# A change to a kernel

A Trainium2 kernel in raw Bass. Each change is traced through the code before it is run; then its result is given, and at the end why.

## The inputs

From the reference program:

~~~python
D_MODEL = 1024
BATCH = 1
SEQ = 256
DEPTH = 1
N_MIXERS = 2
N_ATTN_LAYERS = (DEPTH + N_MIXERS - 1) // N_MIXERS
N_FOURIER_LAYERS = DEPTH // N_MIXERS
N_DIFF_HEADS = 8
DIFF_HEAD_DIM = D_MODEL // N_DIFF_HEADS // 2
DIFF_V_DIM = 2 * DIFF_HEAD_DIM
Q_BLOCK = 128
N_FOURIER_GROUPS = 4
FOURIER_GROUP_DIM = D_MODEL // N_FOURIER_GROUPS
N_EXPERT_GROUPS = 4
EXPERTS_PER_GROUP = 4
N_EXPERTS = N_EXPERT_GROUPS * EXPERTS_PER_GROUP
EXPERT_TOP_K = 2
D_EXPERT = D_MODEL // 2
N_ADA = 6
ADA_INIT_SCALE = 0.5
EPS = 1e-6
N_ATTN_HEADS = 8
ATTN_HEAD_DIM = 64
KV_LATENT = 256
N_IDX_HEADS = 8
IDX_HEAD_DIM = 32
TOPK_MAX = 256
N_RWKV_HEADS = 8
RWKV_HEAD_DIM = 64
DECAY_LORA = 64
AAA_LORA = 64
GATE_LORA = 160
N_GROUPS = 4
EXPERTS_PER_GROUP_2 = 8
N_EXPERTS_2 = N_GROUPS * EXPERTS_PER_GROUP_2
D_EXPERT_2 = 512
TOP_K_EXPERTS = 2
NORM_EPS = 1e-6
GN_EPS = 64e-5
ATTN_W = N_ATTN_HEADS * ATTN_HEAD_DIM
RWKV_W = N_RWKV_HEADS * RWKV_HEAD_DIM
IDX_Q_W = N_IDX_HEADS * IDX_HEAD_DIM
def setup_inputs(seed=0):
    out = dict(first_inputs(seed))
    for name, value in second_inputs(seed + 1).items():
        if name != "x":
            out[name + "_2"] = value
    return out
def setup_inputs(seed=0):
    import zlib
    import numpy as np
    out = dict(_drawn_inputs(seed))
    spreads = {}
    factors = {'norm_mix': 6.666,
     'norm_ffn': 4.158,
     'attn_lam_q1': 3.155,
     'attn_lam_k1': 102.712,
     'attn_lam_q2': 6.639,
     'attn_lam_k2': 8.0,
     'attn_subln': 4.716,
     'router_group_b': 8.0,
     'router_expert_b': 7.964,
     'mix_norm_g_2': 4.313,
     'kv_norm_g_2': 28.621,
     'q_norm_g_2': 30.375,
     'k_norm_g_2': 32.938,
     'rwkv_w2_2': 5.41,
     'rwkv_a0_2': 7.459,
     'rwkv_k_k_2': 200.0,
     'rwkv_k_a_2': 8.0,
     'rwkv_ln_w_2': 200.0,
     'rwkv_ln_b_2': 197.439,
     'moe_norm_g_2': 14.388,
     'router_expert_bias_2': 32.474,
     'rwkv_w0_2': 2.686}
    for name, (base, spread) in spreads.items():
        noise = np.random.default_rng([zlib.crc32(name.encode()), seed]).standard_normal(out[name].shape)
        drawn = base * np.exp(spread * noise) if base else spread * noise
        out[name] = __import__('jax').numpy.asarray(drawn.astype(out[name].dtype))
    for name, factor in factors.items():
        out[name] = (out[name] * factor).astype(out[name].dtype)
    return out
~~~

## The kernel

This version passes the check below. Parts that the changes do not touch are left out, as marked.

~~~python
import math
from contextlib import ExitStack
import numpy as np
import concourse.bass as bass
from concourse import mybir
F32 = mybir.dt.float32
I32 = mybir.dt.int32
ALU = mybir.AluOpType
ACT = mybir.ActivationFunctionType
X = mybir.AxisListType.X
P = 128
S = 256
D = 1024
NT = S // P
KC = D // P
EPS = 1e-6
CELL = 4096
# ... lines 18 to 32 left out
def build(nc, inp, out, debug=None, until=99):
    ctx = ExitStack()
    with ctx:
# ... lines 36 to 38 left out
        def sem(name):
            if name not in sems:
                sems[name] = nc.alloc_semaphore(name)
            return sems[name]
# ... lines 43 to 59 left out
        v_step = chain(nc.vector, "v_chain")
# ... lines 61 to 64 left out
        tmp = sb("tmp", CELL)
        x_sb = sb("x_sb", NT * D)
        xn_sb = sb("xn_sb", NT * D)
        hT_sb = sb("hT_sb", KC * S)
        gate_rows = sb("gate_rows", 2 * D)
        ident = sb("ident", P)
        ones = sb("ones", P)
        before = sb("before", P)
# ... lines 73 to 78 left out
        modc = sb("modc", 4 * KC)
        small = sb("small", 64)
# ... lines 81 to 89 left out
        ps = [ctx.enter_context(nc.psum_tensor(f"ps{i}", [P, 512], F32)) for i in range(8)]
        x3 = x_sb[:, :].rearrange("p (t d) -> p t d", t=NT)
        xn3 = xn_sb[:, :].rearrange("p (t d) -> p t d", t=NT)
        hT = hT_sb[:, :].rearrange("p (c s) -> p c s", c=KC)
        g_b = gate_rows[:, :].rearrange("p (g d) -> p g d", g=2)
# ... lines 95 to 102 left out
        rowsA = tmp[:, 0:P]
        rowsC = tmp[0:16, 2 * P:3 * P]
# ... lines 105 to 108 left out
        PERM_COLS = ["norm_ffn", "ada_b_3", "ada_b_4", "moe_norm_g_2", "ada_b_2_3", "ada_b_2_4"]
        def colP(name):
            i = PERM_COLS.index(name)
            return colsP[:, i * KC:(i + 1) * KC]
        def load_perm(sp):
            vectors = (inp["norm_ffn"][0], inp["ada_b"][0, 3 * D:4 * D], inp["ada_b"][0, 4 * D:5 * D],
                       inp["moe_norm_g_2"][0], inp["ada_b_2"][0, 3 * D:4 * D], inp["ada_b_2"][0, 4 * D:5 * D])
# ... lines 116 to 119 left out
        lam = small[:, 0:8]
        N_ADA_P = 24
        FIRST_ADA = 8
        FIRST_COLS = 1
        def ada_source(w, m, kk):
            return w[2 * kk * P:(2 * kk + 2) * P, m * D:(m + 1) * D].rearrange("(k p) n -> p k n", p=P)
# ... lines 126 to 136 left out
        def load_ada(sp, pieces_):
            for i in pieces_:
                if ada_earlier(i):
                    sp.wait_ge(sem(f"ada_used{ada_turn(i)}"), ada_earlier(i))
                if i < FIRST_ADA:
                    sp.dma_start(first_slot(i), inp["ada_w"][0][i * P:(i + 1) * P, 0:2 * D]).then_inc(sem(f"ada_loaded{i}"), 16)
# ... lines 143 to 147 left out
        def ada_op(v, i, h):
            m, k = i // 4, 2 * (i % 4) + h
            a = acc[:, m * D:(m + 1) * D]
# ... lines 151 to 166 left out
        def load_ada2(sp, k):
# ... lines 168 to 170 left out
            sp.dma_start(ada2_at(k), inp["ada_w_2"][0][k * P:(k + 1) * P, 2 * D:6 * D]).then_inc(sem(f"ada2_loaded{k % 2}"), 16)
        def ada2_ready(eng, k):
            eng.wait_ge(sem(f"ada2_loaded{k % 2}"), 16 * (k // 2 + 1))
        def sum_ada2_cols(v, k):
            ada2_ready(v, k)
            w, s = ada2_at(k)[:, D:3 * D], cond[:, KC + k:KC + k + 1]
            if k == 0:
                ins = v.tensor_scalar(xn_sb[:, :], w, s, None, ALU.mult)
            else:
                v.wait_ge(sem("ada2_cols_summed"), k)
                ins = v.scalar_tensor_tensor(xn_sb[:, :], w, s, xn_sb[:, :], ALU.mult, ALU.add)
            ins.then_inc(sem("ada2_cols_summed"), 1)
        def sum_ada2_rows(v, k):
            ada2_ready(v, k)
            w, s = ada2_at(k).rearrange("p (m n) -> p m n", m=4)[:, 0:4:3, :], cond[:, KC + k:KC + k + 1]
            if k == 0:
                ins = v.tensor_scalar(g_b, w, s, None, ALU.mult)
            else:
                v.wait_ge(sem("ada2_rows_summed"), k)
                ins = v.scalar_tensor_tensor(g_b, w, s, g_b, ALU.mult, ALU.add)
            ins.then_inc(sem("ada2_rows_summed"), 1)
        def load_gate_bias(sp, i, dst):
            m = (2, 5)[i]
            sp.dma_start(dst, inp["ada_b_2"][0:1, m * D:(m + 1) * D]).then_inc(sem(f"g2_bias{i}"), 16)
        def gate_row2(pe, i, bank, bias):
            n = i % 2 * 512
            pe.wait_ge(sem(f"g2_bias{i // 2}"), 16)
            pe.matmul(bank[:, :], ones[:, :], g_b[:, i // 2, n:n + 512], start=True, stop=False)
            pe.matmul(bank[:, :], ones[0:1, :], bias[0:1, n:n + 512], start=False, stop=True).then_inc(sem("g2_psum"), 1)
        def gate_out2(act, i, bank):
            act.wait_ge(sem("g2_psum"), i + 1)
            act.activation(g_b[:, i // 2, i % 2 * 512:(i % 2 + 1) * 512], bank[:, :], ACT.Copy).then_inc(sem("g2_out"), 1)
        def mod_columns2(pe, n):
            vec = xn_sb[:, n * D:(n + 1) * D].rearrange("p (q c) -> p c q", c=KC)
            for c in range(KC):
                last = pe.matmul(ps[0][:, c:c + 1], vec[:, c, :], ones[:, 0:1], start=True, stop=True)
            last.then_inc(sem("modc2_psum"), 1)
        def ada_wait(eng, n):
            last = {}
            for i in range(n):
# ... lines 211 to 223 stand in the diff
            i = 4 * m + 3
            eng.wait_ge(sem(f"ada_used{ada_turn(i)}"), ada_earlier(i) + 1)
# ... lines 226 to 231 left out
        def ada_rows(pe, m, bank0, name):
            for n in range(2):
                last = pe.matmul(ps[bank0 + n][:, :], ones[:, :], acc[:, m * D + n * 512:m * D + (n + 1) * 512],
                                 start=True, stop=True)
            last.then_inc(sem(name), 1)
# ... lines 237 to 274 stand in the diff
            o = (c % 2) * S
# ... lines 276 to 281 stand in the diff
                v.tensor_scalar(dst, src, scale, shift, ALU.mult, ALU.add).then_inc(sem("hT_done_v"), 1)
        def hT_scalar(act, n):
            act.wait_ge(sem("modc_ready"), (1, 2, 3, 4)[n])
            for c in HT_SCALAR:
                act.wait_ge(sem("hT_psum"), 4 * n + c // 2 + 1)
# ... lines 287 to 289 left out
            eng.wait_ge(sem("hT_done_v"), 4 * n + len([x for x in HT_VECTOR if x <= c]))
# ... lines 291 to 295 left out
        def router_w(ne):
            w = router_width(ne)
            return tmp[:, 2048:2048 + KC * w].rearrange("p (c n) -> p c n", c=KC)
        part_logits = tmp[:, 3072:3072 + S]
        def router_pick(pool, ne):
            w = router_width(ne)
            p_step(pool.tensor_copy(unused[:, 0:4 + ne], ident[:, 0:4 + ne]))
            for j in range(1, P // w):
                ins = pool.tensor_tensor(unused[:, 0:4 + ne], unused[:, 0:4 + ne], ident[:, j * w:j * w + 4 + ne], ALU.add)
# ... lines 305 to 339 left out
        def start_sync(sp):
# ... lines 341 to 344 left out
            sp.dma_start(x3, inp["x"][0].rearrange("(t p) d -> p t d", p=P)).then_inc(sem("x_loaded"), 16)
# ... lines 346 to 371 left out
        def start_pool(pool):
            p_step(pool.memset(ident[:, :], 0.0))
            pool.affine_select(out=ident[:, :], in_=ident[:, :], compare_op=ALU.not_equal, fill=1.0, base=0,
                               pattern=[[-1, P]], channel_multiplier=1).then_inc(sem("ident"), 1)
# ... lines 376 to 380 left out
            p_step(pool.affine_select(out=before[:, :], in_=ones[:, :], compare_op=ALU.is_gt, fill=0.0, base=0,
# ... lines 382 to 386 left out
        def start_tensor(pe):
            pe.wait_ge(sem("ident"), 1)
            pe.wait_ge(sem("c_loaded"), 32)
            pe.transpose(ps[2][:, 0:16], rowsC, ident[0:16, 0:16]).then_inc(sem("c_psum"), 1)
# ... lines 391 to 397 stand in the diff
            pe.transpose(ps[0][:, 0:P], rowsA, ident[:, :]).then_inc(sem("colsA_psum"), 1)
            for k in range(6, 8):
                sum_first(pe, k)
            pe.wait_ge(sem("rows_0"), 1)
            for c in range(4):
                last = pe.transpose(ps[3][:, c * P:(c + 1) * P], rows_0[:, c * P:(c + 1) * P], ident[:, :])
            last.then_inc(sem("modc_psum"), 1)
        def start_scalar(act):
            act.wait_ge(sem("c_psum"), 1)
            act.activation(cond[:, :], ps[2][:, 0:16], ACT.Sigmoid).then_inc(sem("sig_c"), 1)
            rms_scalar(act, 0, xn_sb, ("x_loaded", 16, 16))
            act.wait_ge(sem("ada_used7"), 1)
            act.activation(rows_0, ps[1][:, :], ACT.Copy).then_inc(sem("rows_0"), 1)
# ... lines 411 to 417 stand in the diff
        U = H * NT
        qkT = tmp[:, :].rearrange("p (w h s) -> p w h s", w=2, h=H)
        v3 = xn3
# ... lines 421 to 423 left out
        aT = acc[:, 1536:2048].rearrange("p (b n) -> p b n", b=2)
        o_heads = side[:, 6144:8192]
# ... lines 426 to 432 stand in the diff
                return a.rearrange("p (j c) -> p j c", j=2) if len(ps_shift.shape) == 3 else a
            shift, scale = modc[:, vec_shift:vec_shift + KC], modc[:, vec_scale:vec_scale + KC]
            v_step(v.tensor_tensor(shaped(shift), ps_shift, shaped(ada_shift), ALU.add))
            v_step(v.tensor_tensor(shaped(scale), ps_scale, shaped(ada_scale), ALU.add))
            v.scalar_tensor_tensor(scale, scale, 1.0, norm_col, ALU.add, ALU.mult).then_inc(sem("modc_ready"), 1)
            v.wait_ge(sem("modc_ready"), count)
        def per_head(at, hs):
            return st_a[:, at:at + U].rearrange("p (t h) -> p t h", t=NT)[:, :, hs]
        def head_root(act, n, hs):
            act.wait_ge(sem("o_ms"), n + 1)
            act.activation(per_head(208, hs), per_head(224, hs), ACT.Sqrt).then_inc(sem("o_root"), 1)
        def norm_heads(v, n, hs):
            v.wait_ge(sem("o_sq"), U if n else U - 2)
            v.tensor_scalar(per_head(224, hs), per_head(128, hs), 1.0 / P, EPS, ALU.mult, ALU.add).then_inc(sem("o_ms"), 1)
            v.wait_ge(sem("o_root"), n + 1)
            v_step(v.reciprocal(per_head(240, hs), per_head(208, hs)))
# ... lines 449 to 453 left out
        def gate_add(v, i, bank0):
            v.wait_ge(sem("gb_loaded"), 32)
            v.wait_ge(sem("g_psum"), i + 1)
            for n in range(2):
                a = g_b[:, i, n * 512:(n + 1) * 512]
                ins = v.tensor_tensor(a, ps[bank0 + n][:, :], a, ALU.add)
            ins.then_inc(sem("g_out"), 1)
        if True:
            def attention_sync(sp):
# ... lines 463 to 469 left out
                for i, m in enumerate((2, 5)):
                    sp.dma_start(g_b[:, i, :], inp["ada_b"][0:1, m * D:(m + 1) * D].broadcast_to((P, D))).then_inc(
                        sem("gb_loaded"), 16)
                load_ada(sp, range(12, 24))
                sp.wait_ge(sem("v_psum"), H // 2)
                sp.dma_start(cell(4), w_cols(inp["attn_w_out"][0], 0, 512)).then_inc(sem("wo1_loaded0"), 16)
                load_expert(sp, 0, (0, 2))
                sp.wait_ge(sem("v_psum"), H)
# ... lines 478 to 484 left out
            def attention_tensor(pe):
# ... lines 486 to 508 left out
                def scores(u):
# ... lines 510 to 512 left out
                    if u >= 2:
                        pe.wait_ge(sem("att_biased"), u - 1)
# ... lines 515 to 518 left out
                def turn(u):
# ... lines 520 to 522 left out
                    for k in range(2):
                        last = pe.transpose(ps[4][:, k * P:(k + 1) * P], sS[:, u % 3, k * P:(k + 1) * P], ident[:, :])
# ... lines 525 to 536 left out
                def rows_b():
                    pe.wait_ge(sem("rowsB_loaded"), 16 * N_ROWS_B)
                    pe.transpose(ps[5][:, 0:P], rowsB, ident[:, :]).then_inc(sem("colsB_psum"), 1)
                for h in range(H):
                    a, b = 2 * h - 2, 2 * h - 1
                    if h < H:
# ... lines 543 to 545 left out
                    if h < H:
# ... lines 547 to 564 left out
                scores(U - 2)
                scores(U - 1)
                vec_ready(pe, 2)
# ... lines 568 to 574 stand in the diff
            def attention_scalar(act):
                hT_scalar(act, 0)
# ... lines 577 to 585 left out
                def square(u):
                    h, t = u // NT, u % NT
                    act.wait_ge(sem("att_o"), u + 1)
                    if u:
                        act.wait_ge(sem("o_sq"), u)
                    act.activation(unused[:, :], o3[:, t, h * P:(h + 1) * P], ACT.Square,
                                   accum_out=st_a[:, 128 + t * H + h:129 + t * H + h]).then_inc(sem("o_sq"), 1)
                for h in range(H + 1):
# ... lines 594 to 600 left out
                    if h == H:
                        load_sqrt(act, 0)
                    if h >= 2:
                        square(a - 2)
                        square(b - 2)
                    if h == H:
                        head_root(act, 0, slice(0, H - 1))
                    if h < H:
# ... lines 609 to 614 left out
                    if h < H:
# ... lines 616 to 618 left out
                square(U - 2)
                square(U - 1)
                head_root(act, 1, slice(H - 1, H))
            def attention_vector(v):
                v.wait_ge(sem("modc_psum"), FIRST_COLS)
                turned = ps[3][:, :].rearrange("p (c j r) -> p j c r", c=4, j=4)[:, :, :, 0]
                fill_modc(v, 1, 0, KC, turned[:, 0:2, :], turned[:, 2:4, :],
# ... lines 626 to 645 left out
                def first(u):
# ... lines 647 to 653 left out
                    ins.then_inc(sem("att_biased"), 1)
                    v.wait_ge(sem("att_biased"), u + 1)
# ... lines 656 to 659 left out
                def second(u):
# ... lines 661 to 663 left out
                    v_step(v.reciprocal(r, st_a[:, 4 * u + 2:4 * u + 4]))
# ... lines 665 to 672 left out
                for h in range(H + 1):
                    a, b = 2 * h - 2, 2 * h - 1
                    todo = [(i, k) for i in range(ada_at[h], ada_at[h + 1]) for k in range(2)]
                    def fill(n):
                        for _ in range(min(n, len(todo))):
                            ada_op(v, *todo.pop(0))
                    if h == 0:
# ... lines 680 to 686 stand in the diff
                        second(a)
                        second(b)
                        if h == H:
                            gate_add(v, 0, 6)
                            norm_heads(v, 0, slice(0, H - 1))
                        fill(2)
                        third(a)
                        fill(2)
                        third(b)
                    fill(2 * 3)
# ... lines 697 to 699 left out
        def load_router(sp, k, wg, we, bg, be):
# ... lines 701 to 705 left out
            if bg is not None:
                sp.dma_start(tmp[:, 2560:2560 + NG], bg.broadcast_to((P, NG))).then_inc(sem(f"router{k}"), 16)
            sp.dma_start(tmp[:, 2560 + NG:2560 + NG + ne], be.broadcast_to((P, ne))).then_inc(sem(f"router{k}"), 16)
        oT = hT
        def residual(v, g, i, name):
            t, n = g // 2, g % 2
            v.wait_ge(sem(name), g + 1)
            y = tmp[:, g * 512:(g + 1) * 512]
            v_step(v.tensor_tensor(y, ps[g][:, :], g_b[:, i, n * 512:(n + 1) * 512], ALU.mult))
            xs = x3[:, t, n * 512:(n + 1) * 512]
            v.tensor_tensor(xs, xs, y, ALU.add).then_inc(sem(name + "_x"), 1)
# ... lines 717 to 719 left out
        def output_sync(sp):
            load_router(sp, 0, inp["router_group_w"][0], inp["router_expert_w"][0].rearrange("d g e -> d (g e)"),
                        inp["router_group_b"], inp["router_expert_b"].rearrange("a g e -> a (g e)"))
            sp.wait_ge(sem("y1"), 4)
            load_expert(sp, 0, (4, 5))
        def output_pool(pool):
            pool.wait_ge(sem("att_scores"), U)
            clear_router(pool, 0, 16)
            pool.wait_ge(sem("o_sq"), U)
            router_pick(pool, 16)
        def output_tensor(pe):
            pe.wait_ge(sem("g_out"), 1)
            for n, step in enumerate(OT_STEPS):
                if n == 0:
                    pe.wait_ge(sem("o_normed"), 1)
                if step == (0, 1):
                    pe.wait_ge(sem("att_o"), U)
# ... lines 737 to 739 left out
                for c in step:
                    for t in range(NT):
                        o = (c % 2) * S + t * P
                        last = pe.transpose(ps[4 + c // 2][:, o:o + P], o3[:, t, c * P:(c + 1) * P], ident[:, :])
                last.then_inc(sem("oT_psum"), 1)
# ... lines 745 to 750 stand in the diff
                    if g == 0:
                        done = [x for x in OT_ORDER[:i + 1] if (x in OT_SCALAR) == (c in OT_SCALAR)]
                        pe.wait_ge(sem("oT_done_a" if c in OT_SCALAR else "oT_done_v"), len(done))
# ... lines 754 to 763 stand in the diff
            pe.wait_ge(sem("y1_x"), 4)
            ada_rows(pe, 5, 2, "g_psum")
        def output_scalar(act):
            for step in OT_STEPS:
                if step[0] in OT_SCALAR:
                    act.wait_ge(sem("oT_psum"), OT_STEPS.index(step) + 1)
# ... lines 770 to 776 stand in the diff
            norm_heads(v, 1, slice(H - 1, H))
            for step in OT_STEPS:
                if step[0] not in OT_SCALAR:
                    v.wait_ge(sem("oT_psum"), OT_STEPS.index(step) + 1)
# ... lines 781 to 792 stand in the diff
        Q_TAB = QROUNDS * NE_MAX + 4
        QUAD_TABLES = [acc[:, i * NT * Q_TAB:(i + 1) * NT * Q_TAB].rearrange("p (t n) -> p t n", t=NT) for i in range(3)]
# ... lines 795 to 809 left out
        def spare(e):
            return acc[:, 2048 + e * 2048:4096 + e * 2048] if e < 2 else tmp[:, 1792:3840]
# ... lines 812 to 814 left out
        def quad_slots(v, out_, tab, col):
            pos = QUAD_TABLES[0]
            for e in range(4):
                es = slice(e * QSLOTS, (e + 1) * QSLOTS)
                for t in range(NT):
                    p1, m1 = [a[:, t, col + e:col + e + 1] if isinstance(col, int) else a[:, t, bass.ds(col + e, 1)]
                              for a in (pos, tab)]
                    last = v.tensor_scalar(out_[:, t, es], slot_ids[:, 0:QSLOTS], p1, m1, ALU.is_equal, ALU.mult)
            return last
        quad_oh = tmp[:, 1024:1280].rearrange("p (t n) -> p t n", t=NT)
        def route(k, ne, has_bg):
# ... lines 826 to 828 left out
            bias = tmp[:, 2560:2560 + NR]
# ... lines 830 to 833 left out
            def t2(*dims):
                n = int(np.prod(dims))
                a = tmp[:, at[0]:at[0] + n]
# ... lines 837 to 851 left out
            if True:
                def route_pool(pool):
                    pool.iota(prio, pattern=[[-1, 8]], base=8, channel_multiplier=0,
                              allow_small_or_imprecise_dtypes=True).then_inc(sem("prio"), 1)
                    pool.memset(acc[:, 0:2 * D], 0.0)
# ... lines 857 to 869 left out
                def route_vector(v):
# ... lines 871 to 899 left out
                    v_step(v.reciprocal(gw, zs))
                    v.wait_ge(sem("d12_exp"), k + 1)
                    v_step(v.tensor_scalar(w1, d12, 1.0, None, ALU.add))
                    v_step(v.reciprocal(w1, w1))
# ... lines 904 to 934 left out
        def experts_quads(afterwards):
# ... lines 936 to 1065 left out
            def quads_scalar(act):
# ... lines 1067 to 1081 left out
                for h in range(2):
                    act.wait_ge(sem("q_y_done"), 2 * h + 2)
                    act.activation(x3[:, 1, h * 512:(h + 1) * 512], y_ps[2 + h][:, :], ACT.Copy).then_inc(sem("x_last1"), 1)
            def quads_vector(v):
                v.wait_ge(sem("g2_out"), 4)
                rounds = count_rounds(v)
                with v.Fori(0, rounds * NQ) as it:
# ... lines 1089 to 1100 left out
                    v.tensor_tensor(outb[:, 0:512], out_ps[0][:, :], g_b[:, 1, 0:512], ALU.mult).then_inc(sem("q_out0_done"), 1)
                    v.wait_ge(sem("q_used"), 6 * it + 6)
                    v.tensor_tensor(outb[:, 512:1024], out_ps[1][:, :], g_b[:, 1, 512:1024], ALU.mult).then_inc(
                        sem("q_out1_done"), 1)
                for h in range(2):
                    v.wait_ge(sem("q_y_done"), 2 * h + 1)
                    v.tensor_copy(x3[:, 0, h * 512:(h + 1) * 512], y_ps[h][:, :]).then_inc(sem("x_last0"), 1)
            return quads_sync, quads_tensor, quads_scalar, quads_vector
        def route_quads():
# ... lines 1110 to 1133 left out
            if True:
# ... lines 1135 to 1158 left out
                def route_vector(v):
# ... lines 1160 to 1215 left out
                    quad_slots(v, tmp[:, 1280:1536].rearrange("p (t n) -> p t n", t=NT), gate, 0).then_inc(sem("q_oh_done"), 1)
            return route_pool, route_tensor, route_scalar, route_vector
        def experts(k, ne, sides=None, afterwards=None, ahead=True):
# ... lines 1219 to 1263 left out
            with nc.Block() as block:
# ... lines 1265 to 1384 left out
                def _(v):
# ... lines 1386 to 1431 left out
                    for g in range(5):
                        if g < 4:
                            t, h = g // 2, g % 2
                            v.wait_ge(sem("y_done" + n), t + 1)
                            v.tensor_tensor(y_of(g), y_ps[g][:, :], g_b[:, 1, h * 512:(h + 1) * 512], ALU.mult).then_inc(
# ... lines 1437 to 1442 left out
        def ada2_side(eng, it):
            ws, a = acc[:, 2 * D:4 * D], acc[:, 0:2 * D]
            if eng is nc.sync:
                if not isinstance(it, int) or it:
                    eng.wait_ge(sem("ada2_row_used"), it)
                eng.dma_start(ws, inp["ada_w_2"][0][bass.ds(it * P, P), 0:2 * D]).then_inc(sem("ada2_row_loaded"), 16)
# ... lines 1449 to 1452 left out
        def after_first(sp, last_pair):
            sp.dma_start(g_b[:, 0, :], inp["norm_final"].rearrange("(a n) -> a n", a=1).broadcast_to((P, D))).then_inc(
# ... lines 1455 to 1582 left out
        def head_norm(v, sq, st, act_sem, who, a):
            v.wait_ge(sem(act_sem), at(who + "_sq"))
            v_step(v.tensor_reduce(st6[:, st:st + 16], sq.rearrange("p (g d) -> p g d", d=64), X, ALU.add))
            v.tensor_scalar(st6[:, st:st + 16], st6[:, st:st + 16], 1.0 / 64, EPS, ALU.mult, ALU.add).then_inc(sem("norm_vec"), 1)
            v.wait_ge(sem(act_sem), at(who + "_root"))
            v_step(v.reciprocal(st6[:, st:st + 16], st6[:, st + 16:st + 32]))
            g = a.rearrange("p (g d) -> p g d", d=64)
            v.tensor_tensor(g, g, st6[:, st:st + 16].unsqueeze(2).broadcast_to((P, 16, 64)), ALU.mult).then_inc(sem("norm_vec"), 1)
        q_tok = tmp[:, 0:1024].rearrange("p (t d) -> p t d", t=NT)
        kvl = tmp[:, 1024:1536].rearrange("p (t d) -> p t d", t=NT)
        qiT = tmp[:, 1536:2048].rearrange("p (c s) -> p c s", c=2)
        kiT = tmp[:, 2048:2304]
        wi_w = tmp[:, 3008:3072].rearrange("p (c n) -> p c n", c=KC)
        krep = tmp[:, 3072:4096].rearrange("p (c n) -> p c n", c=KC)
        w_idx = small[:, 24:40]
        omm = small[:, 40:55]
# ... lines 1599 to 1605 left out
        if True:
# ... lines 1607 to 1630 left out
            def project_pool(pool):
                pool.memset(mixed[:, 14, :], 0.0).then_inc(sem("mixed_zero"), 1)
                pool.wait_ge(sem("mixed_zero"), 1)
                for m in (M_STRICT, M_INCL, M_16, M_OFF, M_16L, chunk_of):
                    p_step(pool.memset(m, 0.0 if m is M_OFF else 1.0))
                def block_mask(m, size, upper, strict):
                    v3_ = m.rearrange("p (b n) -> p b n", n=size)
                    s_ = 1 if upper else -1
                    p_step(pool.affine_select(out=v3_, in_=v3_, compare_op=ALU.is_gt if strict else ALU.is_ge, fill=0.0,
                                              base=0, pattern=[[s_ * size, P // size], [s_, size]], channel_multiplier=-s_))
                    p_step(pool.affine_select(out=v3_, in_=v3_, compare_op=ALU.is_ge, fill=0.0, base=0,
                                              pattern=[[-size, P // size], [0, size]], channel_multiplier=1))
                    p_step(pool.affine_select(out=v3_, in_=v3_, compare_op=ALU.is_gt, fill=0.0, base=size,
# ... lines 1644 to 1649 left out
                p_step(pool.affine_select(out=chunk_of, in_=chunk_of, compare_op=ALU.is_ge, fill=0.0, base=0,
                                          pattern=[[-32, 4]], channel_multiplier=1))
                p_step(pool.affine_select(out=chunk_of, in_=chunk_of, compare_op=ALU.is_gt, fill=0.0, base=32,
                                          pattern=[[32, 4]], channel_multiplier=-1))
# ... lines 1654 to 1661 stand in the diff
                        p2_ready(pe, 0)
                    for c in range(KC):
# ... lines 1664 to 1692 left out
                    shifted_product(pe, m)
                for m in range(4, SHIFT_NOW):
# ... lines 1695 to 1701 stand in the diff
                    act.activation(q_tok[:, t, :], ps[t][:, :], ACT.Copy).then_inc(sem("pj_out"), 1)
                act.wait_ge(sem("pj_psum"), at("pj_kv", 1))
                act.activation(tmp[:, 1024:1536], ps[2][:, :], ACT.Copy).then_inc(sem("pj_out"), 1)
                act.wait_ge(sem("pj_out"), at("pj_q_out", 2))
                act.activation(acc[:, 4096:5120], tmp[:, 0:1024], ACT.Square).then_inc(sem("pj_out"), 1)
# ... lines 1707 to 1711 left out
                act.activation(st6[:, 4:6], st6[:, 2:4], ACT.Sqrt).then_inc(sem("pj_out"), 1)
                act.wait_ge(sem("norm_vec"), at("q_ms", 1))
                act.activation(st6[:, 32:48], st6[:, 16:32], ACT.Sqrt).then_inc(sem("pj_out"), 1)
                act.wait_ge(sem("pj_psum"), at("pj_qi", 1))
                act.activation(tmp[:, 1536:2048], ps[3][:, :], ACT.Copy).then_inc(sem("pj_out"), 1)
# ... lines 1717 to 1724 left out
                    shifted_own(act, m)
                for m in range(4, SHIFT_NOW):
# ... lines 1727 to 1736 stand in the diff
                for k in range(4):
                    sum_ada2_rows(v, k)
                    sum_ada2_cols(v, k)
                v.wait_ge(sem("pj_out"), at("lat_sq", 2))
                v.tensor_scalar(st6[:, 2:4], st6[:, 0:2], 1.0 / S, EPS, ALU.mult, ALU.add).then_inc(sem("norm_vec"), 1)
                v.wait_ge(sem("pj_out"), at("lat_root", 1))
                v_step(v.reciprocal(st6[:, 6:8], st6[:, 4:6]))
                v.tensor_tensor(kvl, kvl, st6[:, 6:8].unsqueeze(2).broadcast_to((P, NT, S)), ALU.mult).then_inc(sem("norm_vec"), 1)
                head_norm(v, acc[:, 4096:5120], 16, "pj_out", "q", tmp[:, 0:1024])
# ... lines 1746 to 1773 left out
        if True:
# ... lines 1775 to 1781 left out
            def sparse_pool(pool):
# ... lines 1783 to 1786 left out
                for t in range(NT):
                    pool.wait_ge(sem("idx_score"), t + 1)
                    pool.affine_select(out=work[:, t, :], in_=work[:, t, :], compare_op=ALU.is_ge, fill=-BIG, base=t * P,
                                       pattern=[[-1, S]], channel_multiplier=1).then_inc(sem("idx_causal"), 1)
                for t in range(NT):
                    ins = pool.affine_select(out=dst2[:, t, :], in_=dst2[:, t, :], compare_op=ALU.is_ge, fill=1.0e32, base=t * P,
                                             pattern=[[-1, S]], channel_multiplier=1)
                ins.then_inc(sem("dst2"), 1)
            def sparse_tensor(pe):
                pe.wait_ge(sem("idx_relu"), 16)
                pe.wait_ge(sem("norm_vec"), at("lat_normed", 1))
                for c in range(2):
                    for t in range(NT):
                        last = pe.transpose(ps[2][:, c * S + t * P:c * S + (t + 1) * P], kvl[:, t, c * P:(c + 1) * P], ident[:, :])
                last.then_inc(sem("turn_psum"), 1)
                pe.wait_ge(sem("norm_vec"), at("q_normed", 1))
                for c in range(4):
                    for t in range(NT):
                        last = pe.transpose(ps[c // 2][:, (c % 2) * S + t * P:(c % 2) * S + (t + 1) * P],
                                            q_tok[:, t, c * P:(c + 1) * P], ident[:, :])
# ... lines 1807 to 1821 left out
                for c in range(4):
                    for t in range(NT):
                        last = pe.transpose(ps[c // 2][:, (c % 2) * S + t * P:(c % 2) * S + (t + 1) * P],
                                            k_tok[:, t, c * P:(c + 1) * P], ident[:, :])
# ... lines 1826 to 1836 left out
                def turn(u):
# ... lines 1838 to 1842 left out
                    for k in range(2):
                        last = pe.transpose(ps[4 + u % 2][:, k * P:(k + 1) * P], ee[:, u % 2, k * P:(k + 1) * P], ident[:, :])
# ... lines 1845 to 1877 left out
            def sparse_scalar(act):
# ... lines 1879 to 1889 left out
                act.activation(st6[:, 64:80], st6[:, 48:64], ACT.Sqrt).then_inc(sem("k_act"), 1)
# ... lines 1891 to 2145 left out
        if True:
# ... lines 2147 to 2162 left out
            def recur_pool(pool):
                pool.wait_ge(sem("prep_act"), at("tok_out", 3))
                cm = chunk_of.unsqueeze(2).broadcast_to((P, 4, 64))
                for u in range(16):
# ... lines 2167 to 2172 left out
                    pool.memset(small[:, 60:61], 0.0).then_inc(sem("i_spread"), 1)
                    pool.wait_ge(sem("i_spread"), u + 1)
            def recur_tensor(pe):
# ... lines 2176 to 2200 left out
                def steps(u):
# ... lines 2202 to 2239 left out
                    def turned():
                        pe.wait_ge(sem("i_gh"), 2 * u + 1)
                        pe.matmul(ps[B][js, 0:P], mat(b, UH)[:, 64:P], ident[:, :], start=True, stop=True).then_inc(sem("i_sol"), 1)
# ... lines 2243 to 2306 left out
            def recur_vector(v):
                def steps(u):
                    h, t, js, q, b = inst(u)
                    B = 4 * b
                    def first():
# ... lines 2312 to 2314 left out
                        v.tensor_tensor(mat(b, PTA), mat(b, QTA), ident[:, :], ALU.add).then_inc(sem(f"i_q{b}"), 1)
# ... lines 2316 to 2337 left out
                    def maps():
                        v.wait_ge(sem("i_maps"), u + 1)
                        v.tensor_tensor(MT[js, q, 4 * t:4 * t + 4, :], ps[B + 2][js, 0:S].rearrange("p (c d) -> p c d", c=4),
                                        ident[js, js].unsqueeze(1).broadcast_to((64, 4, 64)), ALU.add).then_inc(sem("i_mdone"), 1)
# ... lines 2342 to 2353 left out
        if True:
# ... lines 2355 to 2359 left out
            def scan_tensor(pe):
# ... lines 2361 to 2408 left out
                for t in range(NT):
# ... lines 2410 to 2413 left out
                    for c in range(4):
                        last = pe.transpose(ps[6 + c // 2][:, (c % 2) * S + t * P:(c % 2) * S + (t + 1) * P],
                                            y_flat[:, t, c * P:(c + 1) * P], ident[:, :])
# ... lines 2417 to 2419 left out
            def scan_scalar(act):
                load_sqrt(act, 3)
                for t in range(NT):
# ... lines 2423 to 2425 left out
                    act.activation(st7[:, 8 * t:8 * t + 8], st7[:, 8 * t:8 * t + 8], ACT.Sqrt).then_inc(sem("y_root"), 1)
                for i in range(2):
                    gate_out2(act, i, ps[i])
            def scan_vector(v):
# ... lines 2430 to 2470 left out
                def divide(t):
# ... lines 2472 to 2476 left out
                    v_step(v.reciprocal(m, m))
# ... lines 2478 to 2493 left out
                v.wait_ge(sem("modc2_psum"), 1)
                v.tensor_tensor(modc[:, 3 * KC:4 * KC], ps[0][:, 0:KC], colP("ada_b_2_3"), ALU.add).then_inc(sem("modc2_out"), 1)
        mrg = acc[:, 2048:4096].rearrange("p (c s) -> p c s", c=8)
        mrg_half = acc[:, 0:2048].rearrange("p (c s) -> p c s", c=8)
        if True:
            def merge_sync(sp):
# ... lines 2500 to 2507 left out
                sp.wait_ge(sem("y3"), 4)
                load_group(sp, 0, 2)
                load_group(sp, 0, 3)
            def merge_tensor(pe):
# ... lines 2512 to 2523 left out
                for g in range(4):
# ... lines 2525 to 2527 left out
                    for c in range(KC):
# ... lines 2529 to 2543 stand in the diff
                pool.wait_ge(sem("y_psum"), 2)
                clear_router(pool, 1, NE_MAX)
                router_pick(pool, NE_MAX)
            def merge_vector(v):
                for m in range(8):
                    v.wait_ge(sem("branch"), m + 1)
                    y, h_, g_ = [a.rearrange("p (t n) -> p t n", t=NT) for a in
                                 (ps[4 + m % 4][:, 0:S], mrg_half[:, m, :], mrg[:, m, :])]
# ... lines 2552 to 2564 stand in the diff
                sp.wait_ge(sem(f"x_last{t}"), 2)
                sp.dma_start(out[0, t * P:(t + 1) * P, :], x3[:, t, :]).then_inc(sem("stored"), 16)
# ... lines 2567 to 2618 left out
OUT_SHAPE = (1, S, D)
# ... lines 2620 to 2634 left out
~~~

## The check

Each version is built for the chip and then run in the instruction-level simulator with its race detector on. The run must end, and the outputs must be finite and agree with the reference within bounds. A version can fail by a data race, a semaphore race, a deadlock, NaN or inf, wrong values, a read of memory that it has not written, or a refusal by the build. The simulator fills memory that was never written with NaN and refuses most reads of bytes that still belong to an earlier tile.

## Change 1, to the kernel above

~~~diff
--- before.py
+++ after.py
@@ -211,13 +211,13 @@
                 last[ada_turn(i)] = ada_earlier(i) + 1
             for slot, uses in last.items():
                 eng.wait_ge(sem(f"ada_used{slot}"), uses)
-        def ada_columns(pe, vecs, bank, name, chunks=None, perm=False):
+        def ada_columns(pe, vecs, out_, name, chunks=None, perm=False):
             for n, m in enumerate(vecs):
                 for j in range(KC):
                     if chunks is None or n * KC + j in chunks:
                         vec = acc[:, m * D:(m + 1) * D]
                         vec = vec.rearrange("p (q c) -> p c q" if perm else "p (c q) -> p c q", c=KC)
-                        last = pe.matmul(ps[bank][:, n * KC + j:n * KC + j + 1], vec[:, j, :],
+                        last = pe.matmul(out_[:, n * KC + j:n * KC + j + 1], vec[:, j, :],
                                          ones[:, 0:1], start=True, stop=True)
             last.then_inc(sem(name), 1)
         def vec_ready(eng, m):
@@ -237,38 +237,44 @@
         NORMS = ["norm1", "norm2", "final1", "norm3", "norm4"]
         def load_sqrt(act, col):
             act.activation(small[:, 16 + col:17 + col], ones[:, 0:1], ACT.Sqrt)
-        def rms_scalar(act, n, scr, ready):
-            for t in range(NT):
+        def rms_scalar(act, n, scr, ready, apart=False):
+            def square(t):
                 act.wait_ge(sem(ready[0]), ready[1 + t])
                 act.activation(scr[:, t * D:(t + 1) * D], x3[:, t, :], ACT.Square,
                                accum_out=small[:, 8 + t:9 + t]).then_inc(sem("ssq"), 1)
-            act.wait_ge(sem("ms_done"), n + 1)
-            act.activation(small[:, 12:14], small[:, 10:12], ACT.Sqrt).then_inc(sem("root"), 1)
-        def rms_vector(v, n, out3, weight=None, name="xn_ready", perm=False):
-            v.wait_ge(sem("ssq"), NT * (n + 1))
-            v.tensor_scalar(small[:, 10:12], small[:, 8:10], 1.0 / D, EPS, ALU.mult, ALU.add).then_inc(
+            def root(t):
+                act.wait_ge(sem("ms_done"), NT * n + t + 1)
+                act.activation(small[:, 12 + t:13 + t], small[:, 10 + t:11 + t], ACT.Sqrt).then_inc(sem("root"), 1)
+            square(0)
+            if apart:
+                root(0)
+                square(1)
+            else:
+                square(1)
+                root(0)
+            root(1)
+        def rms_vector(v, n, t, out3, weight=None, name="xn_ready", perm=False):
+            v.wait_ge(sem("ssq"), NT * n + t + 1)
+            v.tensor_scalar(small[:, 10 + t:11 + t], small[:, 8 + t:9 + t], 1.0 / D, EPS, ALU.mult, ALU.add).then_inc(
                 sem("ms_done"), 1)
-            v.wait_ge(sem("root"), n + 1)
-            v_step(v.reciprocal(small[:, 14:16], small[:, 12:14]))
-            for t in range(NT):
-                if perm:
-                    ins = v.tensor_scalar(out3[:, t, :].rearrange("p (c q) -> p c q", c=KC),
-                                          x3[:, t, :].rearrange("p (q c) -> p c q", c=KC),
-                                          small[:, 14 + t:15 + t], None, ALU.mult)
-                elif weight is None:
-                    ins = v.tensor_scalar(out3[:, t, :], x3[:, t, :], small[:, 14 + t:15 + t], None, ALU.mult)
-                else:
-                    ins = v.scalar_tensor_tensor(out3[:, t, :], x3[:, t, :], small[:, 14 + t:15 + t], weight,
-                                                 ALU.mult, ALU.mult)
+            v.wait_ge(sem("root"), NT * n + t + 1)
+            v_step(v.reciprocal(small[:, 14 + t:15 + t], small[:, 12 + t:13 + t]))
+            if perm:
+                ins = v.tensor_scalar(out3[:, t, :].rearrange("p (c q) -> p c q", c=KC),
+                                      x3[:, t, :].rearrange("p (q c) -> p c q", c=KC),
+                                      small[:, 14 + t:15 + t], None, ALU.mult)
+            elif weight is None:
+                ins = v.tensor_scalar(out3[:, t, :], x3[:, t, :], small[:, 14 + t:15 + t], None, ALU.mult)
+            else:
+                ins = v.scalar_tensor_tensor(out3[:, t, :], x3[:, t, :], small[:, 14 + t:15 + t], weight,
+                                             ALU.mult, ALU.mult)
             ins.then_inc(sem(name), 1)
-        def hT_tensor(pe, n):
-            pe.wait_ge(sem("xn_ready"), n + 1)
+        def hT_tensor(pe, n, t):
+            pe.wait_ge(sem("xn_ready"), NT * n + t + 1)
             for c in range(KC):
-                b = ps[4 + c // 2]
-                for t in range(NT):
-                    o = (c % 2) * S + t * P
-                    last = pe.transpose(b[:, o:o + P], xn3[:, t, c * P:(c + 1) * P], ident[:, :])
-                if c % 2:
+                o = (c % 2) * S + t * P
+                last = pe.transpose(ps[4 + c // 2][:, o:o + P], xn3[:, t, c * P:(c + 1) * P], ident[:, :])
+                if c % 2 and t == NT - 1:
                     last.then_inc(sem("hT_psum"), 1)
         def hT_args(n, c):
             m = 2 * (n % 2) * KC
@@ -276,6 +282,7 @@
             return hT[:, c, :], ps[4 + c // 2][:, o:o + S], modc[:, m + c:m + c + 1], modc[:, m + KC + c:m + KC + c + 1]
         HT_VECTOR, HT_SCALAR = (0, 1, 4, 5), (2, 3, 6, 7)
         def hT_vector(v, n):
+            v.wait_ge(sem("modc_ready"), n + 1)
             for c in HT_VECTOR:
                 v.wait_ge(sem("hT_psum"), 4 * n + c // 2 + 1)
                 dst, src, scale, shift = hT_args(n, c)
@@ -391,7 +398,8 @@
             pe.wait_ge(sem("cond"), 1)
             for k in range(2):
                 sum_first(pe, k)
-            hT_tensor(pe, 0)
+            hT_tensor(pe, 0, 0)
+            hT_tensor(pe, 0, 1)
             for k in range(2, 6):
                 sum_first(pe, k)
             pe.wait_ge(sem("rowsA_loaded"), 16 * len(ROWS_A))
@@ -411,7 +419,8 @@
         def start_vector(v):
             v.wait_ge(sem("sig_c"), 1)
             v.tensor_tensor(cond[:, :], cond[:, :], ps[2][:, 0:16], ALU.mult).then_inc(sem("cond"), 1)
-            rms_vector(v, 0, xn3)
+            rms_vector(v, 0, 0, xn3)
+            rms_vector(v, 0, 1, xn3)
             v.wait_ge(sem("colsA_psum"), 1)
             v_step(v.tensor_copy(colsA[:, 0:nA], ps[0][:, 0:nA]))
         H = 8
@@ -426,7 +435,7 @@
         o3 = o_heads.rearrange("p (t d) -> p t d", t=NT)
         dist = (pos_t[:, 0:S], mask_t[:, 0:S])
         st_a = gate_t[:, 0:256]
-        ADA_STEPS = (0, 2, 2, 0, 3, 3, 3, 3, 0)
+        ADA_STEPS = (0, 2, 2, 0, 3, 3, 3, 2, 1)
         ada_at = [8 + sum(ADA_STEPS[:h]) for h in range(H + 2)]
         def fill_modc(v, count, vec_scale, vec_shift, ps_shift, ps_scale, norm_col, ada_shift, ada_scale):
             def shaped(a):
@@ -568,7 +577,11 @@
                 pe.wait_ge(sem("qk_out"), H)
                 pe.wait_ge(sem("v_out"), H)
                 ada_rows(pe, 2, 6, "g_psum")
+                vec_ready(pe, 4)
+                pe.wait_ge(sem("att_biased"), U - 1)
+                ada_columns(pe, (3,), ps[1][:, 0:KC], "modc_psum", perm=True)
                 turn(U - 2)
+                ada_columns(pe, (4,), ps[1][:, KC:2 * KC], "modc_psum", perm=True)
                 turn(U - 1)
                 av(U - 2)
                 av(U - 1)
@@ -680,7 +693,8 @@
                         cols_b()
                     if h:
                         first(a)
-                        fill(1)
+                        if h < H:
+                            fill(1)
                         first(b)
                         if h == 1:
                             lam_final()
@@ -745,6 +759,8 @@
             pe.wait_ge(sem("att_biased"), U)
             for g in range(4):
                 t, n = g // 2, g % 2
+                if g == 1:
+                    pe.wait_ge(sem("modc_ready"), 2)
                 if t == 0:
                     pe.wait_ge(sem(f"wo1_loaded{n}"), 16)
                 for i, c in enumerate(OT_ORDER):
@@ -754,10 +770,9 @@
                     last = pe.matmul(ps[g][:, :], oT[:, c, t * P:(t + 1) * P], cell(4 + n)[:, c, :],
                                      start=(i == 0), stop=(i == KC - 1))
                 last.then_inc(sem("y1"), 1)
-            pe.wait_ge(sem("y1_x"), 1)
-            vec_ready(pe, 4)
-            ada_columns(pe, (3, 4), 0, "modc_psum", perm=True)
-            hT_tensor(pe, 1)
+                if g == 2:
+                    hT_tensor(pe, 1, 0)
+            hT_tensor(pe, 1, 1)
             pe.wait_ge(sem("modc_ready"), 2)
             router_tensor(pe, 0, 16)
             vec_ready(pe, 5)
@@ -770,7 +785,7 @@
                     for c in step:
                         act.activation(oT[:, c, :], ps[4 + c // 2][:, (c % 2) * S:(c % 2 + 1) * S], ACT.Copy, scale=sub08).then_inc(
                             sem("oT_done_a"), 1)
-            rms_scalar(act, 1, xn_sb, ("y1_x", 2, 4))
+            rms_scalar(act, 1, xn_sb, ("y1_x", 2, 4), apart=True)
             hT_scalar(act, 1)
             router_scalar(act, 0)
         def output_vector(v):
@@ -781,12 +796,13 @@
                     for c in step:
                         v.tensor_scalar(oT[:, c, :], ps[4 + c // 2][:, (c % 2) * S:(c % 2 + 1) * S], sub08, None, ALU.mult).then_inc(
                             sem("oT_done_v"), 1)
-            for g in range(4):
-                residual(v, g, 0, "y1")
-            v.wait_ge(sem("modc_psum"), FIRST_COLS + 1)
+            v.wait_ge(sem("modc_psum"), FIRST_COLS + 2)
             v.wait_ge(sem("rows_loaded"), 16 * len(PERM_COLS))
-            fill_modc(v, 2, 2 * KC, 3 * KC, ps[0][:, 0:KC], ps[0][:, KC:2 * KC], colP("norm_ffn"), colP("ada_b_3"), colP("ada_b_4"))
-            rms_vector(v, 1, xn3, perm=True)
+            fill_modc(v, 2, 2 * KC, 3 * KC, ps[1][:, 0:KC], ps[1][:, KC:2 * KC], colP("norm_ffn"), colP("ada_b_3"), colP("ada_b_4"))
+            for t in range(NT):
+                for g in (2 * t, 2 * t + 1):
+                    residual(v, g, 0, "y1")
+                rms_vector(v, 1, t, xn3, perm=True)
             hT_vector(v, 1)
         QSLOTS = 32
         QROUNDS = S // QSLOTS
@@ -1654,8 +1670,9 @@
                 pool.wait_ge(sem("pj_shift"), 4)
                 pool.memset(lora[:, 1024:1536], 0.0).then_inc(sem("lora_zero"), 1)
             def project_tensor(pe):
-                ada_columns(pe, (0, 1), 0, "modc_psum")
-                hT_tensor(pe, 2)
+                ada_columns(pe, (0, 1), ps[0], "modc_psum")
+                hT_tensor(pe, 2, 0)
+                hT_tensor(pe, 2, 1)
                 hT_wait(pe, 2)
                 for t in range(NT):
                     if t == 0:
@@ -1695,7 +1712,7 @@
                     shifted_product(pe, m)
             def project_scalar(act):
                 rms_scalar(act, 2, xn_sb, ("x_new0", 2, 4))
-                rms_scalar(act, 3, xn_sb, ("x_ready", 1, 1))
+                rms_scalar(act, 3, xn_sb, ("x_ready", 1, 2))
                 hT_scalar(act, 2)
                 for t in range(NT):
                     act.wait_ge(sem("pj_psum"), at("pj_q", t + 1))
@@ -1727,10 +1744,12 @@
                     shifted_own(act, m)
             def project_vector(v):
                 v.wait_ge(sem("nf_loaded"), 16)
-                rms_vector(v, 2, x3, weight=g_b[:, 0, :], name="x_ready")
-                v.wait_ge(sem("modc_psum"), FIRST_COLS + 2)
+                for t in range(NT):
+                    rms_vector(v, 2, t, x3, weight=g_b[:, 0, :], name="x_ready")
+                v.wait_ge(sem("modc_psum"), FIRST_COLS + 3)
                 fill_modc(v, 3, 0, KC, ps[0][:, 0:KC], ps[0][:, KC:2 * KC], colA("mix_norm_g_2", 0, KC), colB("ada_b_2", 0, KC), colB("ada_b_2", KC, KC))
-                rms_vector(v, 3, xn3)
+                for t in range(NT):
+                    rms_vector(v, 3, t, xn3)
                 hT_vector(v, 2)
                 v.tensor_scalar(omm, colsB[:, MU0:MU0 + 15], -1.0, 1.0, ALU.mult, ALU.add).then_inc(sem("omm"), 1)
                 v.wait_ge(sem("hT_psum"), 12)
@@ -2529,15 +2548,17 @@
                         last = pe.matmul(ps[g][:, :], mrg[:, c, t * P:(t + 1) * P], out_w[n][:, c, :],
                                          start=(c == 0), stop=(c == KC - 1))
                     last.then_inc(sem("y3"), 1)
+                    if g == 2:
+                        hT_tensor(pe, 3, 0)
                 pe.wait_ge(sem("y3_x"), 1)
                 mod_columns2(pe, 1)
-                hT_tensor(pe, 3)
+                hT_tensor(pe, 3, 1)
                 router_tensor(pe, 1, 32)
                 for i in range(2, 4):
                     gate_row2(pe, i, ps[i], bias_ffn)
             def merge_scalar(act):
                 load_sqrt(act, 2)
-                rms_scalar(act, 4, tmp, ("y3_x", 2, 4))
+                rms_scalar(act, 4, tmp, ("y3_x", 2, 4), apart=True)
                 hT_scalar(act, 3)
                 router_scalar(act, 1)
             def merge_pool(pool):
@@ -2552,13 +2573,16 @@
                     v_step(v.tensor_tensor(h_, y, gates_sb[:, 2 + m // 4, m % 4, :, :], ALU.mult))
                     v.tensor_tensor(g_, h_, gates_sb[:, m // 4, m % 4, :, :], ALU.add).then_inc(sem("branch_out"), 1)
                 v.wait_ge(sem("g2_out"), 2)
-                for g in range(4):
-                    residual(v, g, 0, "y3")
+                for t in range(NT):
+                    for g in (2 * t, 2 * t + 1):
+                        residual(v, g, 0, "y3")
+                    if t:
+                        v.wait_ge(sem("modc2_psum"), 2)
+                    rms_vector(v, 4, t, xn3, perm=True)
                 v.wait_ge(sem("modc2_psum"), 2)
                 scale = modc[:, 2 * KC:3 * KC]
                 v_step(v.tensor_tensor(scale, ps[0][:, 0:KC], colP("ada_b_2_4"), ALU.add))
                 v.scalar_tensor_tensor(scale, scale, 1.0, colP("moe_norm_g_2"), ALU.add, ALU.mult).then_inc(sem("modc_ready"), 1)
-                rms_vector(v, 4, xn3, perm=True)
                 hT_vector(v, 3)
         def store(sp):
             for t in range(NT):
~~~

### Trace

1. The hunks in order.
   - `ada_columns` takes a PSUM view instead of a bank number.
   - `rms_scalar` and `rms_vector` work per token tile t, on columns `small[8+t]`, `[10+t]`, `[12+t]`, `[14+t]`. Semaphores `ssq`, `ms_done`, `root`, and `xn_ready` or `x_ready`, count by t.
   - `hT_tensor` takes t and increments `hT_psum` only at t = 1. `hT_vector` gains a wait on `modc_ready`.
   - The start code makes two calls of each.
   - `ADA_STEPS` moves one piece from h = 7 to h = 8. `fill(1)` is skipped at h = 8.
   - `attention_tensor` computes vectors 3 and 4 into `ps[1]` columns 0 to 15.
   - `output_tensor` waits `modc_ready` 2 at g = 1 and transposes tile 0 after g = 2. `output_scalar` uses `apart=True`. `output_vector` fills modc first.
   - Project: new `modc_psum` and `x_ready` counts.
   - Merge: the same split of norm 4, with `tmp` as scratch.

2. Counts of the norm chain. Calls n = 0..4 each add 2 to `ssq`, `ms_done` and `root`, and the waits are 2n+1 and 2n+2. For n = 4 they are 9 and 10, out of a total of 10. `xn_ready` receives 2 each from n = 0, 1, 3, 4, since n = 2 increments `x_ready`. The totals are 2, 4, 6, 8. `hT_tensor(pe, 2, t)` waits 5 and 6, and `hT_tensor(pe, 3, t)` waits 7 and 8. These match.

3. Norm 0. The scalar queue runs square(0), square(1), root(0), root(1). Vector t = 0 waits `ssq` 1, increments `ms_done` to 1, waits `root` 1, and writes `xn3[:, 0, :]`. Does that hit the square scratch in `xn_sb`? Square(0) used the same half and is complete at `ssq` 1. Square(1) uses columns 1024 and up. Closed.

4. Reuse of `small`. `root` for tile t writes `small[12+t]` after an `ms_done` that Vector sends after its earlier reciprocal, itself closed by `v_step`. In project, square(0) of n = 3 writes `small[8]` after `x_ready` 1, sent after the tile-0 mean read it. Square(1) waits `x_ready` 2, so `x3[:, 1, :]` is already rescaled. This is why the pair changed from (1, 1) to (1, 2). Vector in place on `x3[:, 1, :]` runs beside square(0) on `x3[:, 0, :]`: disjoint.

5. Can project deadlock? Scalar ends n = 2 with root(1), needing `ms_done` 6, sent by `rms_vector(v, 2, 1, ...)` before anything of n = 3. Then n = 3 needs `x_ready` 1 and 2, already on the way. Vector waits `modc_psum` 4: 1 from start, 2 from attention, 1 from `project_tensor`, which issues it first. No cycle.

6. `hT_tensor` split. For t = 1 the four odd c give four increments of `hT_psum`, as before. Tile 0 was transposed earlier on the same queue. The Trainium skill's TensorE page says matmuls start and complete in program order, so the increment covers both tiles. All these writes are transposes with no open accumulation in banks 4 to 7, so cleared written-bits hurt nothing.

7. Pieces. `ada_at` sums to 8 + (0+2+2+0+3+3+3+2+1) = 24 at index 9. `ada_at[8]` is 23, so h = 8 takes piece 23 with two operations, consumed by the first `fill(2)`. Vector 4 ends at piece 19. `ada_at[6]` = 18 and `ada_at[7]` = 21, so it is summed during h = 6, well before `vec_ready(pe, 4)`. Piece 23 is needed by `vec_ready(pe, 5)` in output. The sync queue issues load 23 before it waits for `v_psum`; it depends on an earlier use of its slot, not on the tail.

8. `ps[1]` in attention. Are the last scores still there? `pe.wait_ge(sem("att_biased"), U - 1)` is 15, so first(14) is complete but first(15) need not be. `scores(u)` waits `att_biased` u-1, which means banks alternate by parity of u. If odd u used `ps[1]`, columns 0 to 15 of scores(15) would be overwritten. The bank lines are left out. There are two score products per u. With 64-row heads they would sit on different row tiles, and the PSUM page says different row tiles may not access one bank at once, so a pair of banks per parity is plausible: `ps[0]`, `ps[1]` for even u. Then 15 is exactly the count needed. Nothing printed contradicts it.

9. Ordering around it. Vector at h = 8 runs first(14), first(15), the seconds, then `gate_add` on `g_psum` 1. PE sends `g_psum` before the new waits, and first(14) needs scores(14), which PE also issues before them. No cycle. The second call writes `ps[1][:, KC:2*KC]` at local columns 0 to 7, matching `ps[1][:, KC:2 * KC]` in `fill_modc`.

10. Output. Vector waits `modc_psum` 3: 1 from start and 2 from attention. `fill_modc` reads `ps[1]` and sends `modc_ready` 2. PE waits for that before g = 1 writes `ps[1]`, so the read is ordered. Vector's fill precedes residual 0 and needs no `y1`. Does `rows_loaded` need `y1`? The issuing call of `load_perm` is left out; the printed output queue has only the router loads before its `y1` wait. This stays open only as unseen text.

11. Interleave in output. After g = 2 PE waits `xn_ready` 3. Vector needs `y1` 2 for residuals 0 and 1, then `ssq` 3. Scalar square(0) needs `y1_x` 2 and root(0) needs `ms_done` 3. All precede residual 2, so PE proceeds to g = 3 and `y1` 4. Square(1) waits `y1_x` 4, after root(0), as `apart` arranges. Without it, square(1) would block root(0) in a cycle.

12. Memory there. Tile-0 transposes write banks 4 to 7. At g = 0 PE waited for every `oT_done`, so old readers are finished, and gate banks 6 and 7 were released by `g_out`. `hT` aliases `oT`, still read by g = 3, but hT writes wait `hT_psum` 5 or more, sent after `hT_tensor(pe, 1, 1)`. The removed `y1_x` 1 guarded bank 0; the router now follows `xn_ready` 4, after all residuals. Bank 2 keeps its `y1_x` 4 guard.

13. Merge. `xn_sb` holds the column sums for `mod_columns2`. Tile 0 overwrites sum 0, whose product was awaited through `modc2_psum` 1 in `scan_vector`. Tile 1 overwrites sum 1 only after `modc2_psum` 2. PE issues `mod_columns2(pe, 1)` after `hT_tensor(pe, 3, 0)`, which needs only vector tile 0. So there is no cycle. Bank 0 is written after `y3_x` 1.

14. Scratch `tmp` in merge: square(0) writes `tmp[:, 0:1024]`, whose residual temporaries are consumed at `y3_x` 2. Residuals 2 and 3 use 1024 to 2047, and square(1) follows `y3_x` 4. Disjoint.

15. modc visibility. The VectorE page warns that its drain does not make a same-engine read-after-write safe. In merge the scale write is now directly before `hT_vector(v, 3)`. The added `v.wait_ge(sem("modc_ready"), n + 1)` is 4 there, and the counts are 1, 2, 3, 4. Closed.

16. Weighing. No fault appears in printed lines. The riskiest new access is the early write of `ps[1]`; its line is the `att_biased` wait at U - 1 with the left-out bank choice, followed by the `modc_ready` 2 wait before g = 1. A stale unseen wait on `xn_ready` or `x_ready` is the other risk. The forecast is a pass.

Verdict before the run: it passes the check (chance of passing: 80 in 100).

### Result

The version passed the check. It also gave the right result on a Trainium2 chip.

## Why change 1 passed

A near version failed with a data race:

~~~text
RaceCondition: Single-core race (core 0)
READ(modc) without proper synchronization with prior op WRITE(modc) which is DVE instruction #1001, but this READ is only synchronized with DVE instructions through #1000.
Prior Instruction I-7237 : DVE TensorScalarPtr wait:S[v_chain]>=270 out=[dt.float32@modc_set+16:[[32, 128], [1, 8]]] in=[dt.float32@modc_set+16:[[32, 128], [1, 8]], 1, dt.float32@colsP_set+24:[[48, 128], [1, 8]]] op0=AluOpType.add reverse0=False op1=AluOpType.mult reverse1=False apply_transpose=False is_tensor_scalar_addr=False is_scalar_tensor_tensor=True is_tensor_tensor_scan=False negate_second_output=False  update:S[modc_ready]++1
[cut]
~~~

From that version to this one:

~~~diff
--- before.py
+++ after.py
@@ -283,4 +283,5 @@
         HT_VECTOR, HT_SCALAR = (0, 1, 4, 5), (2, 3, 6, 7)
         def hT_vector(v, n):
+            v.wait_ge(sem("modc_ready"), n + 1)
             for c in HT_VECTOR:
                 v.wait_ge(sem("hT_psum"), 4 * n + c // 2 + 1)
~~~

The place most easily broken is the end of `merge_vector`. `rms_vector(v, 4, xn3, perm=True)` used to stand between the write of `scale` and `hT_vector(v, 3)`. Its `root` wait, which answers a later Vector instruction, and its `v_step` on the reciprocal then ordered that write before the reads. The change moves the norm ahead. The `scalar_tensor_tensor` on `modc[:, 2*KC:3*KC]` is now followed at once by the `tensor_scalar` calls that take `modc` columns as pointer scalars.

The wait on `hT_psum` 13 does not help: the PE's tile-1 transposes follow `xn_ready` 8, sent before the `scale` write. The added `v.wait_ge(sem("modc_ready"), n + 1)` asks for 4, which is reached only by that write's own increment.

The near version lacks only this line. Its message names the writer: `modc_set+16` is column 2 * KC, `colsP_set+24` is `moe_norm_g_2`, and the update is `modc_ready`. The read was synchronised only through #1000, likely the preceding `v_step` add; the reader is likely the first `tensor_scalar` of `hT_vector(v, 3)`. The other three fills already wait inside `fill_modc`.

The deciding rule is in the message and on the VectorE page: same-engine order does not make a read-after-write safe. That page measured stale per-partition scalars on trn2. The near version on a chip: not run.

The trace in hindsight. The forecast was right. Step 15 decided it: it found the `scale` write directly before `hT_vector(v, 3)` and closed it with count 4. Step 16 ranked the early write of `ps[1]` as the riskiest access instead, though the near failure lay at `modc`. One slip: step 12 says `hT_psum` 5 is "sent after `hT_tensor(pe, 1, 1)`"; it is sent inside that call, by its c = 1 transpose, still after g = 3. Step 8 guessed the score banks from left-out lines, and step 10 left the place of `load_perm` open. The pass shows that no race or deadlock arose from them in the simulator, and the chip run gave the right result; the bank layout itself remains unprinted.

To carry over. When a block is moved from between a Vector write and the Vector instructions that read it as a pointer scalar, list the waits that go with the block and check that a wait on the write's own increment or on a later Vector completion, or an explicit drain of Vector, still stands before the read.
